# mLSTM head output: normaliser folded into the RMS norm, with the work of the "m", "o" and "z" steps redistributed between ScalarE and VectorE

A Trainium2 kernel in raw Bass, reviewed for correctness before it was run.

## The reference

~~~python
import numpy as np
import jax
import jax.numpy as jnp
from jax import lax
D_MODEL = 1024
BATCH = 1
SEQ = 512
DEPTH = 2
DEC_BATCH = 8
DEC_SEQ = 4
PAST_LEN = 4096
PAGE_SIZE = 128
HG_HEADS = 4
HG_DK = 128
HG_DV = 128
GLA_HEADS = 4
GLA_DK = 64
GLA_DV = 128
GLA_RANK = 16
GLA_GATE_NORM = 16.0
ML_HEADS = 4
ML_DK = 128
ML_DV = 128
N_BRANCH = 3
BRANCH_W = 512
D_FF = 2816
CHUNK = 64
EPS = 1e-6
NEG_BIG = -1e30
_SPLIT_SIZES = (
    HG_HEADS * HG_DK, HG_HEADS * HG_DK, HG_HEADS * HG_DV, HG_HEADS * HG_DV,
    GLA_HEADS * GLA_DK, GLA_HEADS * GLA_DK, GLA_HEADS * GLA_DV, GLA_HEADS * GLA_DV,
    GLA_RANK,
    ML_HEADS * ML_DK, ML_HEADS * ML_DK, ML_HEADS * ML_DV, ML_HEADS * ML_DV,
    ML_HEADS, ML_HEADS,
    N_BRANCH * D_MODEL,
)
D_IN = int(sum(_SPLIT_SIZES))
_SPLIT_IDX = [int(v) for v in np.cumsum(_SPLIT_SIZES)[:-1]]
kernel_name = "hybrid_hgrn2_gla_mlstm_macaron_step"
def rmsnorm(x, g):
    xf = x.astype(jnp.float32)
    y = xf * lax.rsqrt(jnp.mean(xf * xf, axis=-1, keepdims=True) + EPS)
    return (y * g.astype(jnp.float32)).astype(x.dtype)
def head_rmsnorm(o, g):
    return o * lax.rsqrt(jnp.mean(o * o, axis=-1, keepdims=True) + EPS) * g.astype(jnp.float32)
def split_heads(t, h):
    b, l, _ = t.shape
    return t.reshape(b, l, h, -1).transpose(0, 2, 1, 3)
def merge_heads(t):
    b, h, l, d = t.shape
    return t.transpose(0, 2, 1, 3).reshape(b, l, h * d)
def chunk_len(length):
    return CHUNK if length % CHUNK == 0 else length
def to_chunks(t, c):
    b, h, l = t.shape[:3]
    t = t.reshape((b, h, l // c, c) + t.shape[3:])
    return jnp.moveaxis(t, 2, 0)
def from_chunks(t):
    t = jnp.moveaxis(t, 0, 2)
    b, h, n, c = t.shape[:4]
    return t.reshape((b, h, n * c) + t.shape[4:])
def gated_linear_scan(q, k, v, logf, s0):
    c = chunk_len(q.shape[2])
    tri = jnp.tril(jnp.ones((c, c), dtype=bool))
    def step(s, inp):
        qc, kc, vc, gc = inp
        b = jnp.cumsum(gc, axis=2)
        diff = b[:, :, :, None, :] - b[:, :, None, :, :]
        decay = jnp.exp(jnp.where(tri[:, :, None], diff, NEG_BIG))
        att = jnp.einsum('bhtd,bhsd,bhtsd->bhts', qc, kc, decay)
        o = (jnp.einsum('bhts,bhsv->bhtv', att, vc)
             + jnp.einsum('bhtd,bhdv->bhtv', qc * jnp.exp(b), s))
        b_end = b[:, :, -1:, :]
        s_new = (jnp.exp(b_end[:, :, 0, :])[..., None] * s
                 + jnp.einsum('bhsd,bhsv->bhdv', kc * jnp.exp(b_end - b), vc))
        return s_new, o
    s_fin, o = lax.scan(step, s0, (to_chunks(q, c), to_chunks(k, c), to_chunks(v, c), to_chunks(logf, c)))
    return from_chunks(o), s_fin
def mlstm_scan(q, k, v, logi, logf, c0, n0, m0):
    c = chunk_len(q.shape[2])
    tri = jnp.tril(jnp.ones((c, c), dtype=bool))
    def step(carry, inp):
        cst, n, m = carry
        qc, kc, vc, ic, fc = inp
        b = jnp.cumsum(fc, axis=-1)
        log_d = jnp.where(tri, b[..., :, None] - b[..., None, :] + ic[..., None, :], NEG_BIG)
        inter = b + m[..., None]
        m_t = jnp.maximum(inter, jnp.max(log_d, axis=-1))
        d = jnp.exp(log_d - m_t[..., None])
        w_inter = jnp.exp(inter - m_t)
        qk = jnp.einsum('bhtd,bhsd->bhts', qc, kc) * d
        num = (jnp.einsum('bhts,bhsv->bhtv', qk, vc)
               + w_inter[..., None] * jnp.einsum('bhtd,bhdv->bhtv', qc, cst))
        den = jnp.sum(qk, axis=-1) + w_inter * jnp.einsum('bhtd,bhd->bht', qc, n)
        h = num / jnp.maximum(jnp.abs(den), jnp.exp(-m_t))[..., None]
        m_new = m_t[..., -1]
        w_s = jnp.exp(b[..., -1:] - b + ic - m_new[..., None])
        carry_decay = jnp.exp(b[..., -1] + m - m_new)
        c_new = carry_decay[..., None, None] * cst + jnp.einsum('bhs,bhsd,bhsv->bhdv', w_s, kc, vc)
        n_new = carry_decay[..., None] * n + jnp.einsum('bhs,bhsd->bhd', w_s, kc)
        return (c_new, n_new, m_new), h
    (c_f, n_f, m_f), h = lax.scan(
        step, (c0, n0, m0),
        (to_chunks(q, c), to_chunks(k, c), to_chunks(v, c), to_chunks(logi, c), to_chunks(logf, c)))
    return from_chunks(h), c_f, n_f, m_f
def swiglu_half(x, g, w_up, w_down):
    h = rmsnorm(x, g)
    gate, up = jnp.split(h @ w_up, 2, axis=-1)
    return x + 0.5 * ((jax.nn.silu(gate) * up) @ w_down)
def mixer(h, l, lb, p, st):
    dt = h.dtype
    f32 = lambda t: t.astype(jnp.float32)
    s_hg, s_gla, c_ml, n_ml, m_ml = [f32(s) for s in st]
    (hq, hf, hi, hg, gq, gk, gv, gg, glr, mq, mk, mv, mo, mi, mf, mg) = jnp.split(
        h @ p['w_in'][l], _SPLIT_IDX, axis=-1)
    zf = f32(hf)
    f_hg = lb + (1.0 - lb) * jax.nn.sigmoid(zf)
    log_f = jnp.log(f_hg)
    k_hg = (1.0 - lb) * jax.nn.sigmoid(-zf)
    o_hg, s_hg_new = gated_linear_scan(
        split_heads(jax.nn.silu(f32(hq)), HG_HEADS), split_heads(k_hg, HG_HEADS),
        split_heads(f32(hi), HG_HEADS), split_heads(log_f, HG_HEADS), s_hg)
    o_hg = merge_heads(head_rmsnorm(o_hg, p['hgrn_out_norm'][l])) * jax.nn.silu(f32(hg))
    log_a = jax.nn.log_sigmoid(f32(glr @ p['gla_w_gate_lr'][l]) + f32(p['gla_b_gate'][l])) / GLA_GATE_NORM
    o_gla, s_gla_new = gated_linear_scan(
        split_heads(f32(gq) * (GLA_DK ** -0.5), GLA_HEADS), split_heads(f32(gk), GLA_HEADS),
        split_heads(f32(gv), GLA_HEADS), split_heads(log_a, GLA_HEADS), s_gla)
    o_gla = merge_heads(head_rmsnorm(o_gla, p['gla_out_norm'][l])) * jax.nn.silu(f32(gg))
    logi = (f32(mi) + f32(p['mlstm_b_i'][l])).transpose(0, 2, 1)
    logfm = jax.nn.log_sigmoid(f32(mf) + f32(p['mlstm_b_f'][l])).transpose(0, 2, 1)
    h_ml, c_new, n_new, m_new = mlstm_scan(
        split_heads(f32(mq), ML_HEADS), split_heads(f32(mk) * (ML_DK ** -0.5), ML_HEADS),
        split_heads(f32(mv), ML_HEADS), logi, logfm, c_ml, n_ml, m_ml)
    o_ml = merge_heads(head_rmsnorm(h_ml, p['mlstm_out_norm'][l])) * jax.nn.sigmoid(f32(mo))
    b_, l_, _ = h.shape
    branches = jnp.stack([o_hg, o_gla, o_ml], axis=2).astype(dt)
    proj = jnp.einsum('blcw,cwd->blcd', branches, p['w_branch'][l])
    gates = jax.nn.sigmoid(mg).reshape(b_, l_, N_BRANCH, D_MODEL)
    merged = jnp.einsum('blcd,blcd->bld', gates, proj)
    y = merged @ p['w_out'][l]
    return y, (s_hg_new, s_gla_new, c_new, n_new, m_new)
def trunk(x, states, p):
    lb_soft = jax.nn.softmax(p['hgrn_lb_raw'].astype(jnp.float32), axis=0)
    lb_all = jnp.cumsum(lb_soft, axis=0) - lb_soft[0]
    outs = ([], [], [], [], [])
    for l in range(DEPTH):
        x = swiglu_half(x, p['ffn1_norm'][l], p['ffn1_w_up'][l], p['ffn1_w_down'][l])
        y, st = mixer(rmsnorm(x, p['mix_norm'][l]), l, lb_all[l], p, tuple(s[l] for s in states))
        x = x + y
        x = swiglu_half(x, p['ffn2_norm'][l], p['ffn2_w_up'][l], p['ffn2_w_down'][l])
        for acc, s in zip(outs, st):
            acc.append(s)
    return rmsnorm(x, p['final_norm']), tuple(jnp.stack(a) for a in outs)
def setup_inputs(seed: int = 0) -> dict:
    key = jax.random.key(seed)
    ks = jax.random.split(key, 32)
    nrm = lambda k, shape, scale: jax.random.normal(k, shape, jnp.float32) * scale
    gain = lambda k, shape: 1.0 + nrm(k, shape, 0.02)
    hd = (DEPTH, DEC_BATCH)
    return {
        "x_prompt": nrm(ks[0], (BATCH, SEQ, D_MODEL), 1.0),
        "x_sample": nrm(ks[1], (DEC_BATCH, DEC_SEQ, D_MODEL), 1.0),
        "state_hgrn": nrm(ks[2], hd + (HG_HEADS, HG_DK, HG_DV), 0.5),
        "state_gla": nrm(ks[3], hd + (GLA_HEADS, GLA_DK, GLA_DV), 1.0),
        "state_mlstm_C": nrm(ks[4], hd + (ML_HEADS, ML_DK, ML_DV), 0.5),
        "state_mlstm_n": nrm(ks[5], hd + (ML_HEADS, ML_DK), 0.5),
        "state_mlstm_m": nrm(ks[6], hd + (ML_HEADS,), 1.0),
        "ffn1_norm": gain(ks[7], (DEPTH, D_MODEL)),
        "ffn1_w_up": nrm(ks[8], (DEPTH, D_MODEL, 2 * D_FF), D_MODEL ** -0.5),
        "ffn1_w_down": nrm(ks[9], (DEPTH, D_FF, D_MODEL), D_FF ** -0.5),
        "mix_norm": gain(ks[10], (DEPTH, D_MODEL)),
        "w_in": nrm(ks[11], (DEPTH, D_MODEL, D_IN), D_MODEL ** -0.5),
        "hgrn_lb_raw": nrm(ks[12], (DEPTH, HG_HEADS * HG_DK), 0.1),
        "hgrn_out_norm": gain(ks[13], (DEPTH, HG_DV)),
        "gla_w_gate_lr": nrm(ks[14], (DEPTH, GLA_RANK, GLA_HEADS * GLA_DK), GLA_RANK ** -0.5),
        "gla_b_gate": nrm(ks[15], (DEPTH, GLA_HEADS * GLA_DK), 0.1),
        "gla_out_norm": gain(ks[16], (DEPTH, GLA_DV)),
        "mlstm_b_i": nrm(ks[17], (DEPTH, ML_HEADS), 0.1),
        "mlstm_b_f": jnp.linspace(3.0, 6.0, ML_HEADS, dtype=jnp.float32)[None, :] + nrm(ks[18], (DEPTH, ML_HEADS), 0.1),
        "mlstm_out_norm": gain(ks[19], (DEPTH, ML_DV)),
        "w_branch": nrm(ks[20], (DEPTH, N_BRANCH, BRANCH_W, D_MODEL), BRANCH_W ** -0.5),
        "w_out": nrm(ks[21], (DEPTH, D_MODEL, D_MODEL), D_MODEL ** -0.5),
        "ffn2_norm": gain(ks[22], (DEPTH, D_MODEL)),
        "ffn2_w_up": nrm(ks[23], (DEPTH, D_MODEL, 2 * D_FF), D_MODEL ** -0.5),
        "ffn2_w_down": nrm(ks[24], (DEPTH, D_FF, D_MODEL), D_FF ** -0.5),
        "final_norm": gain(ks[25], (D_MODEL,)),
    }
def reference(x_prompt, x_sample, state_hgrn, state_gla, state_mlstm_C, state_mlstm_n, state_mlstm_m,
              ffn1_norm, ffn1_w_up, ffn1_w_down, mix_norm, w_in, hgrn_lb_raw, hgrn_out_norm,
              gla_w_gate_lr, gla_b_gate, gla_out_norm, mlstm_b_i, mlstm_b_f, mlstm_out_norm,
              w_branch, w_out, ffn2_norm, ffn2_w_up, ffn2_w_down, final_norm):
    p = dict(ffn1_norm=ffn1_norm, ffn1_w_up=ffn1_w_up, ffn1_w_down=ffn1_w_down, mix_norm=mix_norm,
             w_in=w_in, hgrn_lb_raw=hgrn_lb_raw, hgrn_out_norm=hgrn_out_norm,
             gla_w_gate_lr=gla_w_gate_lr, gla_b_gate=gla_b_gate, gla_out_norm=gla_out_norm,
             mlstm_b_i=mlstm_b_i, mlstm_b_f=mlstm_b_f, mlstm_out_norm=mlstm_out_norm,
             w_branch=w_branch, w_out=w_out, ffn2_norm=ffn2_norm, ffn2_w_up=ffn2_w_up,
             ffn2_w_down=ffn2_w_down, final_norm=final_norm)
    bp = (DEPTH, BATCH)
    zero_states = (
        jnp.zeros(bp + (HG_HEADS, HG_DK, HG_DV), jnp.float32),
        jnp.zeros(bp + (GLA_HEADS, GLA_DK, GLA_DV), jnp.float32),
        jnp.zeros(bp + (ML_HEADS, ML_DK, ML_DV), jnp.float32),
        jnp.zeros(bp + (ML_HEADS, ML_DK), jnp.float32),
        jnp.zeros(bp + (ML_HEADS,), jnp.float32),
    )
    y_prompt, ps = trunk(x_prompt, zero_states, p)
    y_sample, ss = trunk(x_sample, (state_hgrn, state_gla, state_mlstm_C, state_mlstm_n, state_mlstm_m), p)
    return (y_prompt, y_sample, ps[0], ps[1], ps[2], ps[3], ps[4], ss[0], ss[1], ss[2], ss[3], ss[4])
_drawn_inputs = setup_inputs
def setup_inputs(seed=0):
    import zlib
    import numpy as np
    out = dict(_drawn_inputs(seed))
    spreads = {}
    factors = {'ffn1_norm': 2.777,
     'hgrn_out_norm': 17.89,
     'gla_out_norm': 20.216,
     'mlstm_out_norm': 23.489,
     'ffn2_norm': 5.245,
     'final_norm': 7.84}
    for name, (base, spread) in spreads.items():
        noise = np.random.default_rng([zlib.crc32(name.encode()), seed]).standard_normal(out[name].shape)
        drawn = base * np.exp(spread * noise) if base else spread * noise
        out[name] = jnp.asarray(drawn.astype(out[name].dtype))
    for name, factor in factors.items():
        out[name] = (out[name] * factor).astype(out[name].dtype)
    return out
~~~

## The kernel before

This version passed the check below.

Parts that the change does not touch are left out, as marked.

~~~python
import numpy as np
from contextlib import ExitStack
import concourse.bass as bass
from concourse import mybir
F32, F32R, U8 = mybir.dt.float32, mybir.dt.float32r, mybir.dt.uint8
ALU = mybir.AluOpType
ACT = mybir.ActivationFunctionType
P = 128
D_MODEL, D_FF, DEPTH = 1024, 2816, 2
SEQ, DEC_B, DEC_T = 512, 8, 4
SMP = DEC_B * DEC_T
TOK = SEQ + SMP
HALF = TOK // 2
KT = D_MODEL // P
HEADS, CH = 4, 128
NCH = SEQ // CH
LEVELS = 7
S_LEVELS = 2
EPS = 1e-6
FF_BLOCK = 8
FF_TILES = D_FF // P
FF_LAST = FF_TILES - 2 * FF_BLOCK
FFN_TILES = 2 * FF_TILES + 3 * KT
HQ, HF, HI, HG, SMALL, GQ, GK, GV, GG = 0, 4, 8, 12, 16, 17, 19, 21, 25
MIX_TILES = 102
MIX_PIECES = 90
MIX_T0 = MIX_P0 = FFN_TILES
FFN2_T0, FFN2_P0 = MIX_T0 + MIX_TILES, MIX_P0 + MIX_PIECES
TILES, PIECES = FFN2_T0 + FFN_TILES, FFN2_P0 + FFN_TILES
G0, B0, ML, G1, B1, G2, B2, WO = (29, 29), (37, 37), (45, 41), (61, 57), (69, 65), (77, 69), (85, 77), (93, 81)
ONE = 1
RING = 2
RAW = 2
assert TILES % 2 == 0 and PIECES % 2 == 0 and RING == RAW == 2
PG = {"next ffn1": 0, "mix": 8, "ffn2": 16}
P_HN, P_BG, P_BI, P_BF, P_LR = 24, 27, 29, 30, 31
NPAR = P_LR + 256
C_ID, C_DIAG, C_NEG = 0, 128, 256
C_NEGS = C_NEG + 128
C_SEL = C_NEGS + 32
C_BM = C_SEL + 512
NCONST = C_BM + 8
def scan_steps(br):
    if br < 2:
        s = [(("v", br, 0), 2), (("v", br, 1), 2), (("d", br, 0), 2), (("d", br, 1), 4)]
        s += [(("lv", br, l), 7) for l in range(1, LEVELS + 1)]
        s += [(("k", br, 0), 3), (("k", br, 1), 1), (("u", br, 0), 7)]
    else:
        s = [(("v", br, 0), 2), (("v", br, 1), 2)] + [(("a", br, h), 6) for h in range(HEADS)]
        s += [(("k", br, 0), 7), (("k", br, 1), 2), (("u", br, 0), 7), (("un", br, 0), 5), (("ns", br, 0), 1)]
    for h in range(HEADS):
        s += [(("m", br, h), 3)] if br == 2 else []
        s += [(("o", br, h), 8 if br == 2 else 4), (("z", br, h), 8)]
    return s
def weave(tiles, steps, keep=2):
    out, n, spent = [], 0, 0
    parts = []
    for t in tiles:
        parts += [("part", t[1], 0), ("tile", t[1], 1)] if t[0] == "tile" else [t]
    total = sum(w for _, w in steps)
    for s, w in steps:
        out.append(s)
        spent += w
        upto = round(spent * (len(parts) - keep) / total)
        out += parts[n:upto]
        n = upto
    return out + parts[n:]
def mixer_order():
# ... lines 69 to 79 left out
ORDER = mixer_order()
ONE_SIDED = ("tile", "part", "branch", "out", "stab", "exps")
STEP_NO = {s: i for i, s in enumerate([s for s in ORDER if s[0] not in ONE_SIDED])}
NSTEPS = len(STEP_NO)
# ... lines 84 to 88 left out
class Chain:
    def __init__(self, eng, sem):
        self.eng, self.sem, self.base, self.n = eng, sem, ONE, 0
    def did(self, ins):
        ins.then_inc(self.sem, 1)
        self.n += 1
    def sync(self):
        self.eng.wait_ge(self.sem, self.base + self.n)
    def link(self, ins):
        self.did(ins)
        self.sync()
    def loop(self, reg, per):
        outer = Chain(self.eng, self.sem)
# ... lines 102 to 104 left out
    def end(self, outer, per, times):
        self.sync()
        assert self.n <= per, self.n
        if self.n < per:
            self.eng.sem_inc(self.sem, per - self.n)
        self.base, self.n = outer.base, outer.n + per * times
def build(nc, wst, xT, par_d, lb_d, const_d, lvm_d, fg_d, st_h, st_g, st_c, st_n, st_m,
          yT, p_h, p_g, p_c, p_n, s_h, s_g, s_c, s_n, s_m, x_keep):
    ctx = ExitStack()
    with ctx:
# ... lines 115 to 123 left out
        X, _ = sb("X", [P, KT, TOK])
        Hh, _ = sb("Hh", [P, KT, TOK], F32R)
        Hl, _ = sb("Hl", [P, KT, TOK], F32R)
        raw, _ = sb("raw", [P, RAW, 1024])
        Wh, _ = sb("Wh", [P, RING, 1024], F32R)
        Wl, _ = sb("Wl", [P, RING, 1024], F32R)
        const, _ = sb("const", [P, NCONST])
        ones, _ = sb("ones", [P, P])
        par, _ = sb("par", [P, NPAR])
        parL, _ = sb("parL", [P, DEPTH, 31])
        lvm, _ = sb("lvm", [P, LEVELS * P], U8)
        lbs, _ = sb("lbs", [P, DEPTH, 4])
        lbc, _ = sb("lbc", [P, 8])
        lbt, _ = sb("lbt", [P, 24])
        fg, _ = sb("fg", [P, KT])
        epsc, _ = sb("epsc", [P, 1])
        tmp, tmp_at = sb("tmp", [P, 6, TOK])
        vblk, _ = sb("vblk", [SMP, 1024], at=tmp_at + 3 * TOK * 4)
        dec, _ = sb("dec", [P, HEADS, NCH])
        decs, _ = sb("decs", [P, HEADS, DEC_B])
        wrow, _ = sb("wrow", [P, TOK])
        colG, _ = sb("colG", [P, 16])
        colW, _ = sb("colW", [P, 16])
        colS, _ = sb("colS", [SMP, 8])
        nst, nst_at = sb("nst", [SMP + HEADS, P])
        nS, _ = sb("nS", [P, SMP])
        nP, _ = sb("nP", [P, HEADS, NCH])
        nO, _ = sb("nO", [P, SMP + HEADS])
        nOt, _ = sb("nOt", [SMP + HEADS, P], at=nst_at)
        m0, _ = sb("m0", [HEADS, DEC_B])
        mO, _ = sb("mO", [HEADS, 1 + DEC_B])
        mch, _ = sb("mch", [HEADS, 1 + NCH])
        arena = top[0]
        setA, a_at = sb("setA", [P, 16, TOK])
# ... lines 158 to 172 left out
        SETS = [setA, setB, setA]
# ... lines 174 to 177 left out
        KB = [kbuf[:, :, :], R1[1][:, 2:4, :], R1[2]]
        KTOK = [R1[0], R1[1][:, 0:2, :], kbuf[:, :, :]]
        OB = [R1[0], kbuf[:, :, :], kbuf[:, :, :]]
        OH = [oh[0], oh[1], oh[0]]
        OL = [olo[0], olo[1], olo[0]]
        dps = [ctx.enter_context(nc.psum_tensor(f"dense{i}", [P, 2, 512], F32)) for i in range(2)]
        SA = ctx.enter_context(nc.psum_tensor("SA", [P, 2, 512], F32))
        SB = ctx.enter_context(nc.psum_tensor("SB", [P, 2, 512], F32))
        def sem(name):
            return ctx.enter_context(nc.semaphore(name))
# ... lines 188 to 203 left out
        x_read = sem("x_read")
        la_1, la_2, la_3 = sem("la_1"), sem("la_2"), sem("la_3")
        lr_used = sem("lr_used")
        pe_step, dve_step, act_step = sem("pe_step"), sem("dve_step"), sem("act_step")
        step_began = sem("step_began")
        split_began = sem("split_began")
        dve_began = sem("dve_began")
        row_x = sem("row_x")
        row_y = sem("row_y")
        row_e = sem("row_e")
        st_upd = sem("st_upd")
        m_in = sem("m_in")
        st_in = [sem("st_in0"), sem("st_in1")]
        st_out = [sem("st_out0"), sem("st_out1")]
        st_mem = sem("st_mem")
        d_exp, e_exp, d_abs = sem("d_exp"), sem("e_exp"), sem("d_abs")
        h_rs, h_of, h_hi, h_lo = sem("h_rs"), sem("h_of"), sem("h_hi"), sem("h_lo")
        br_sig = sem("br_sig")
        mg_f, mg_hi, mg_lo = sem("mg_f"), sem("mg_hi"), sem("mg_lo")
        x_back = sem("x_back")
        y_ready, y_out = sem("y_ready"), sem("y_out")
        out_sem = sem("out_sem")
        ident = const[:, C_ID:C_ID + 128]
        diag = const[:, C_DIAG:C_DIAG + 128]
        def mask(l):
            return lvm[:, (l - 1) * P:l * P]
        def halves(ap):
            return ap.rearrange("p (a b) -> p a b", a=2)
        def f32(ap):
            return ap.bitcast(F32)
        def kt(br, h):
# ... lines 235 to 237 left out
        block = ctx.enter_context(nc.Block())
        @block.sync
        def _(sp):
            sp.sem_inc(raw_free, RAW)
# ... lines 242 to 246 left out
        def _(pool):
            pool.sem_inc(w_used, RING - 1)
            with pool.Fori(0, DEPTH * PIECES // 2) as it:
                for j in range(2):
                    pool.wait_ge(raw_in[j], it * 16 + 16)
                    pool.wait_ge(w_used, it * 2 + (j + 1))
                    pool.sem_inc(split_began, 1)
                    pool.tensor_scalar(Wh[:, j, :], raw[:, j, :], 1.0, 0.0, ALU.mult, ALU.add).then_inc(glink, 1)
                    pool.wait_ge(glink, it * 4 + (2 * j + 1))
                    pool.tensor_tensor(Wl[:, j, :], raw[:, j, :], f32(Wh[:, j, :]), ALU.subtract).then_inc(glink, 1)
# ... lines 257 to 260 left out
        def _(pe):
            def dense(p, t, ring, slot, use, hi, lo, k0, nk, first=None, part=None):
# ... lines 263 to 265 left out
                for k in range(nk) if part is None else range(part * nk // 2, (part + 1) * nk // 2):
# ... lines 267 to 269 left out
                    for n, (w, x) in enumerate(((Wh, hi), (Wh, lo), (Wl, hi))):
                        for a in range(2):
                            mm = pe.matmul(dps[slot][:, a, 0:HALF], w[:, ring, w0:w0 + 128],
                                           x[:, k, a * HALF:(a + 1) * HALF],
                                           start=(k == 0 and n == 0), stop=(k == nk - 1 and n == 2))
# ... lines 275 to 320 left out
            def step(L, s):
# ... lines 322 to 327 left out
                Q, K, V = R0[br], KB[br], R2[br]
# ... lines 329 to 453 left out
                elif kind == "z":
# ... lines 455 to 462 left out
                    for a in range(2):
                        mm = pe.matmul(SA[:, a, 0:HALF], ones[:, :], tmp[:, 2, a * HALF:(a + 1) * HALF],
                                       start=True, stop=True)
                mm.then_inc(pe_step, 1)
# ... lines 467 to 487 left out
                    tile(L, WO[0] + m, Hh, Hl, first=(mg_lo, L * KT) if m == 0 else None)
                pe.wait_ge(tile_done, ONE + L * TILES + (FFN2_T0 - 1))
                pe.sem_inc(w_used, 1)
                pe.sem_inc(tile_done, 1)
                ffn(L, FFN2_T0, FFN2_P0, L * 3 + 2, 1)
            rms(3 * DEPTH)
        @block.scalar
        def _(act):
            ch = Chain(act, alink)
            act.sem_inc(alink, ONE)
            act.sem_inc(act_step, ONE)
            act.sem_inc(slot_free[0], ONE)
            def act_norm(n, L=None):
                act.wait_ge(rms_sum, n + 1)
                ch.sync()
                ch.link(act.activation(halves(tmp[:, 2, :]), SB[:, :, 0:HALF], ACT.Ln, bias=epsc[:, :],
                                       scale=1.0 / D_MODEL))
                act.activation(tmp[:, 2, :], tmp[:, 2, :], ACT.Exp, scale=-0.5).then_inc(rs_ready, 1)
                if L is None:
                    return
                for k in range(KT):
                    act.wait_ge(norm_h, L * KT + (k + 1))
                    act.activation(Hh[:, k, :], tmp[:, k % 2, :], ACT.Copy).then_inc(norm_hi, 1)
            def ffn(L, t0, norm_no, which):
                act_norm(norm_no)
                for b, nf in enumerate((FF_BLOCK, FF_BLOCK, FF_LAST)):
                    off = b * 24
                    with act.Fori(0, nf // 2) as i:
                        for j in range(2):
                            f = L * (2 * FF_TILES) + (which * FF_TILES + b * FF_BLOCK + j) + i * 2
                            use = L * (TILES // 2) + ((t0 + off) // 2 + j + 1) + i * 2
# ... lines 519 to 521 left out
                            act.activation(Ah[:, bass.ds(i * 2 + j, 1), :], tmp[:, j:j + 1, :],
                                           ACT.Copy).then_inc(ffn_hi, 1)
                if which:
                    for m in range(KT):
                        use = L * (TILES // 2) + (t0 + off + 2 * nf + m) // 2 + 1
                        scaled_hi(Hh, m, 0, m % 2, use)
            def scaled_hi(dst, m, g0, slot, use):
                act.wait_ge(slot_free[slot], ONE + use)
                act.activation(dst[:, m, :], X[:, m, :], ACT.Copy,
                               scale=par[:, g0 + m:g0 + m + 1]).then_inc(norm_hi, 1)
            def tile_wait(L, t):
                act.wait_ge(tile_done, ONE + L * TILES + (MIX_T0 + t + 1))
            def tile(L, t):
                slot = (MIX_T0 + t) % 2
                ps = dps[slot][:, :, 0:HALF]
                free = slot_free[slot]
                if t in range(HQ, HF) or t in range(HG, SMALL) or t in range(GG, G0[0]):
                    tile_wait(L, t)
                    act.wait_ge(free, ONE + L * (TILES // 2) + (MIX_T0 + t) // 2)
                    act.activation(halves(tmp[:, t % 2, :]), ps, ACT.Sigmoid).then_inc(sig_done, 1)
                elif t in range(HF, HI):
                    tile_wait(L, t)
                    act.activation(halves(R1[0][:, t - HF, :]), ps, ACT.Sigmoid).then_inc(sig_done, 1)
                    act.activation(halves(kbuf[:, t - HF, :]), ps, ACT.Sigmoid, scale=-1.0).then_inc(free, 1)
                elif t in range(GQ, GK):
                    tile_wait(L, t)
                    for e in range(2):
                        ins = act.activation(halves(R0[1][64 * e:64 * e + 64, 2 * (t - GQ) + e, :]),
                                             dps[slot][64 * e:64 * e + 64, :, 0:HALF], ACT.Copy, scale=0.125)
                        ch.did(ins)
                    ch.sync()
                    act.sem_inc(free, 1)
                elif t in range(HI, HG) or t in range(GK, GG) or t in range(ML[0], ML[0] + 12):
# ... lines 555 to 562 left out
                    else:
                        u = t - ML[0]
                        dst = (R0, R1, R2)[u // 4][2][:, u % 4, :]
                        if u // 4 == 1:
                            scale = float(P) ** -0.5
                    act.activation(halves(dst), ps, ACT.Copy, scale=scale).then_inc(free, 1)
                elif t in range(ML[0] + 12, G1[0]):
                    tile_wait(L, t)
                    act.activation(halves(R3[2][:, t - ML[0] - 12, :]), ps, ACT.Sigmoid).then_inc(free, 1)
                elif t >= G0[0]:
                    m = [t - g[0] for g in (G0, G1, G2) if 0 <= t - g[0] < KT][0]
                    tile_wait(L, t)
                    act.activation(halves(gates[:, m, :]), ps, ACT.Sigmoid).then_inc(free, 1)
            def dma_state(L, i, store):
                if i < 4:
# ... lines 578 to 592 left out
            def step(L, s):
# ... lines 594 to 596 left out
                act.wait_ge(pe_step, ONE + no + 1)
                ch.sync()
                if kind == "rows":
                    act.wait_ge(la_1, L + 1)
                    for i in range(2):
                        ch.did(act.activation(halves(setB[:, 4 + i, :]), (SA, SB)[i][:, :, 0:HALF], ACT.Abs,
                                              bias=par[:, P_BG + i:P_BG + i + 1]))
                    ch.did(act.activation(rows[0:4, 2, :], rows[0:4, 1, :], ACT.Abs,
                                          bias=par[0:4, P_BF:P_BF + 1]))
                    ch.sync()
                    ch.link(act.activation(setB[:, 6:8, :], setB[:, 4:6, :], ACT.Exp, scale=-1.0))
                    act.activation(setB[:, 6:8, :], setB[:, 6:8, :], ACT.Ln, bias=1.0).then_inc(la_2, 1)
                    act.wait_ge(la_3, L * 1 + 1)
                    ch.did(act.activation(setB[:, 4:6, :], setB[:, 4:6, :], ACT.Exp, scale=1.0 / 16))
                    ch.link(act.activation(rows[0:4, 2, :], rows[0:4, 2, :], ACT.Exp, scale=-1.0))
                    act.activation(rows[0:4, 2, :], rows[0:4, 2, :], ACT.Ln, bias=1.0).then_inc(row_y, 1)
                elif kind == "v":
                    ch.did(act.activation(V[:, 2 * h:2 * h + 2, 0:SEQ], SA[:, :, :], ACT.Copy))
                    ch.did(act.activation(vts[:, 2 * h:2 * h + 2, :].rearrange("p a b -> p (a b)"),
                                          SB[0:SMP, 0, 0:2 * P], ACT.Copy))
                elif kind == "a":
                    act.wait_ge(d_exp, (L * HEADS + h) + 1)
                    act.activation(att[:, h, 0:SEQ], att[:, h, 0:SEQ], ACT.Exp).then_inc(e_exp, 1)
                    act.activation(att[0:SMP, h, SEQ:TOK], att[0:SMP, h, SEQ:TOK], ACT.Exp).then_inc(e_exp, 1)
                elif kind == "k":
                    nt = 2 if br == 1 else 4
                    if h == 0:
                        for i in range(nt):
                            src = (SA, SB)[i // 2]
                            if br == 2:
                                for c in range(NCH):
                                    cs = slice(c * CH, (c + 1) * CH)
                                    ch.did(act.activation(Tk[:, i, cs], src[:, i % 2, cs], ACT.Copy,
                                                          scale=colW[:, c * 4 + i:c * 4 + i + 1]))
                            elif i % 2 == 0:
                                ch.did(act.activation(Tk[:, i:i + 2, 0:SEQ], src[:, :, :], ACT.Copy))
                    elif br == 2:
                        for i in range(nt):
                            ch.did(act.activation(kts[:, i, :], SA[0:SMP, 0, i * P:(i + 1) * P], ACT.Copy,
                                                  scale=colS[:, 4 + i:5 + i]))
                    else:
                        ch.did(act.activation(kts[:, 0:nt, :].rearrange("p a b -> p (a b)"),
                                              SA[0:SMP, 0, 0:nt * P], ACT.Copy))
                elif kind == "ns":
                    ch.link(act.activation(nOt[:, :], SA[0:SMP + HEADS, 0, 0:P], ACT.Copy))
                    act.dma_start(s_n[L, :, :], nOt[0:SMP, :]).then_inc(out_sem, 16)
                    act.dma_start(p_n[L, :, :], nOt[SMP:SMP + HEADS, :]).then_inc(out_sem, 16)
                elif kind == "m":
                    ch.did(act.activation(tmp[:, 3, 0:SEQ], SA[:, 0, :], ACT.Copy))
                    ch.did(act.activation(tmp[:, 3, SEQ:TOK], SA[:, 1, 0:SMP], ACT.Copy))
                elif kind == "o":
                    if h == 0:
                        act.wait_ge(dve_step, ONE + L * NSTEPS + (STEP_NO[("u", br, 0)] + 1))
                        for i in range(2 if br == 1 else 4):
                            dst = (p_h, p_g, p_c)[br]
                            act.dma_start(dst[L, i, :, :], K[:, i, 3 * CH:4 * CH]).then_inc(out_sem, 16)
                    if br == 2:
                        act.activation(tmp[:, 5, 0:SEQ], SB[:, 0, :], ACT.Abs).then_inc(d_abs, 1)
                        act.activation(tmp[:, 5, SEQ:TOK], SB[:, 1, 0:SMP], ACT.Abs).then_inc(d_abs, 1)
                    if br < 2:
                        ch.did(act.activation(O[:, h, 0:SEQ], SA[:, 0, :], ACT.Copy))
                        ch.did(act.activation(O[:, h, SEQ:TOK], SA[:, 1, 0:SMP], ACT.Copy))
                        ch.did(act.activation(tmp[:, 2, 0:SEQ], SA[:, 0, :], ACT.Square))
                        ch.did(act.activation(tmp[:, 2, SEQ:TOK], SA[:, 1, 0:SMP], ACT.Square))
                    n = st_no(br, h)
                    if 0 < n < 9 and (br != 1 or h % 2 == 0):
                        act.wait_ge(st_out[(n - 1) % 2], L * 80 + 16 * ((n - 1) // 2 + 1))
                        dma_state(L, n + 1, False)
                elif kind == "z":
                    idx = L * 12 + (br * 4 + h)
                    ch.link(act.activation(halves(tmp[:, 5, :]), SA[:, :, 0:HALF], ACT.Ln, bias=epsc[:, :],
                                           scale=1.0 / P))
                    act.activation(tmp[:, 5, :], tmp[:, 5, :], ACT.Exp, scale=-0.5).then_inc(h_rs, 1)
                    act.wait_ge(h_of, idx + 1)
                    act.activation(OH[br][:, h, :], O[:, h, :], ACT.Copy).then_inc(h_hi, 1)
                    if br != 1 or h % 2 == 1:
                        act.wait_ge(st_upd, idx + 1)
                        dma_state(L, st_no(br, h), True)
                ch.sync()
                act.sem_inc(act_step, 1)
            act.dma_start(parL[:, :, :], par_d).then_inc(par_in, 16)
            for i in range(4):
                act.dma_start(X[:, 2 * i:2 * i + 2, :], xT[:, 2 * i:2 * i + 2, :]).then_inc(x_in[i], 16)
            act.dma_start(const[:, :], const_d).then_inc(consts_in, 16)
            act.dma_start(kbuf[:, 0:2, 0:448], lvm_d).then_inc(consts_in, 16)
            act.dma_start(lbt[:, 0:8], lb_d).then_inc(consts_in, 16)
            act.dma_start(fg[:, :], fg_d).then_inc(consts_in, 16)
            act.wait_ge(par_in, 16)
            for m in range(KT):
                act.wait_ge(x_in[m // 2], 16)
                act.activation(Hh[:, m, :], X[:, m, :], ACT.Copy,
                               scale=parL[:, DEPTH - 1, m:m + 1]).then_inc(norm_hi, 1)
            act.wait_ge(const_ready, 1)
            act.activation(lbt[:, 8:16], lbt[:, 8:16], ACT.Exp).then_inc(const_ready, 1)
            with act.Fori(0, DEPTH) as L:
# ... lines 692 to 698 left out
                for s in ORDER:
# ... lines 700 to 705 left out
                    elif s[0] == "out":
                        act.dma_start(s_m[L, :, :], mO[:, :]).then_inc(out_sem, 16)
                        for m in range(KT):
                            act.wait_ge(mg_f, (L * KT + m) + 1)
                            act.activation(Hh[:, m, :], X[:, m, :], ACT.Copy).then_inc(mg_hi, 1)
                        act.wait_ge(mg_lo, (L + 1) * KT)
                        act.wait_ge(x_read, L * 32 + 16)
# ... lines 713 to 731 left out
        def _(dve):
# ... lines 733 to 736 left out
            TT, TS, STT = dve.tensor_tensor, dve.tensor_scalar, dve.scalar_tensor_tensor
# ... lines 738 to 761 left out
            def ffn(L, t0, norm_no, which):
# ... lines 763 to 765 left out
                for b, nf in enumerate((FF_BLOCK, FF_BLOCK, FF_LAST)):
                    off = b * 24
                    with dve.Fori(0, nf // 2) as i:
                        for j in range(2):
                            use = L * (TILES // 2) + ((t0 + off) // 2 + j + 1) + i * 2
                            f = L * (2 * FF_TILES) + (which * FF_TILES + b * FF_BLOCK + j) + i * 2
                            dve.wait_ge(tile_done, ONE + L * TILES + (t0 + off + 2 * j + 1) + i * 4)
                            TT(halves(tmp[:, 4 + j, :]), dps[0][:, :, 0:HALF], rs, ALU.mult).then_inc(slot_free[0], 1)
                            dve.wait_ge(tile_done, ONE + L * TILES + (t0 + off + 2 * j + 2) + i * 4)
                            TT(halves(tmp[:, j, :]), dps[1][:, :, 0:HALF], rs, ALU.mult).then_inc(slot_free[1], 1)
                            dve.wait_ge(slot_free[1], ONE + use)
                            dve.wait_ge(silu_done, f + 1)
# ... lines 778 to 781 left out
                    if b < 2:
                        with dve.Fori(0, 2) as i:
                            for j in range(4):
                                dve.wait_ge(tile_done, ONE + L * TILES + (t0 + off + 2 * nf + j + 1) + i * 4)
                                xs = X[:, bass.ds(i * 4 + j, 1), :].rearrange("p a (b c) -> p (a b) c", b=2)
                                STT(xs, dps[j % 2][:, :, 0:HALF], 0.5, xs, ALU.mult,
                                    ALU.add).then_inc(slot_free[j % 2], 1)
                ssq_start()
                for m in range(KT):
                    t = t0 + off + 2 * nf + m
                    dve.wait_ge(tile_done, ONE + L * TILES + (t + 1))
                    STT(halves(X[:, m, :]), dps[m % 2][:, :, 0:HALF], 0.5, halves(X[:, m, :]), ALU.mult,
                        ALU.add).then_inc(slot_free[m % 2], 1)
                    dve.wait_ge(slot_free[m % 2], ONE + L * (TILES // 2) + (t // 2 + 1))
                    square_sum(slice(m, m + 1))
# ... lines 797 to 800 left out
            def tile(L, t):
# ... lines 802 to 806 left out
                if t in silu_no:
# ... lines 808 to 815 left out
                    dst = (R0[0][:, t, :] if t < HF else R3[0][:, t - HG, :] if t < SMALL
                           else R3[1][:, t - GG, :])
                    TT(halves(dst), ps, halves(tmp[:, t % 2, :]), ALU.mult).then_inc(free, 1)
                elif t == SMALL:
                    dve.wait_ge(tile_done, ONE + L * TILES + (g + 1))
# ... lines 821 to 885 left out
            def qkt_update(br, l):
# ... lines 887 to 890 left out
                T = R1[br] if br == 0 else R1[1][:, 0:2, :]
# ... lines 892 to 904 left out
            def step(L, s):
# ... lines 906 to 934 left out
                elif kind == "lv":
# ... lines 936 to 956 left out
                    if h == LEVELS:
                        T = R1[br][:, 0:nt, :]
                        ch.did(dve.tensor_copy(dec[:, 0:nt, :], T[:, :, 0:SEQ:CH]))
                        ch.did(dve.tensor_copy(decs[:, 0:nt, :], T[:, :, SEQ:TOK:DEC_T]))
                elif kind == "a":
                    for c in range(NCH):
                        cs = slice(c * CH, (c + 1) * CH)
                        ch.did(STT(att[:, h, cs], SA[:, 0, cs], colG[:, c * 4 + h:c * 4 + h + 1],
                                   const[:, C_NEG:C_NEG + 128], ALU.add, ALU.min))
                    ch.did(STT(att[0:SMP, h, SEQ:TOK], SB[0:SMP, 0, 0:32], colS[:, h:h + 1],
                               const[0:SMP, C_NEGS:C_NEGS + 32], ALU.add, ALU.min))
                    ch.sync()
                    dve.sem_inc(d_exp, 1)
                    ch.did(TT(Q[:, h, 0:SEQ], Q[:, h, 0:SEQ], SB[:, 1, :], ALU.mult))
                    ch.did(TT(Q[:, h, SEQ:TOK], Q[:, h, SEQ:TOK], SB[:, 0, 64:96], ALU.mult))
                    ch.did(dve.tensor_copy(dec[:, h, :], SB[:, 1, CH - 1:SEQ:CH]))
                    ch.did(dve.tensor_copy(decs[:, h, :], SB[:, 0, 64 + DEC_T - 1:96:DEC_T]))
                    dve.wait_ge(e_exp, (L * HEADS + h) * 2 + 2)
                    ch.did(TT(att[:, h, 0:SEQ], att[:, h, 0:SEQ], SA[:, 1, :], ALU.mult))
                    ch.did(TT(att[0:SMP, h, SEQ:TOK], att[0:SMP, h, SEQ:TOK], SB[0:SMP, 0, 32:64], ALU.mult))
                elif kind == "u":
                    for i in range(nt):
                        ch.did(dve.tensor_copy(K[:, i, 0:CH], (SA, SB)[i // 2][:, i % 2, 0:CH]))
                    for c in range(1, NCH):
                        ch.sync()
                        for i in range(nt):
                            cs, ps = slice(c * CH, (c + 1) * CH), slice((c - 1) * CH, c * CH)
                            ch.did(STT(K[:, i, cs], K[:, i, ps], dec[:, i, c:c + 1],
                                       (SA, SB)[i // 2][:, i % 2, cs], ALU.mult, ALU.add))
                elif kind == "un":
                    U = SA[:, 0, 0:16].rearrange("p (h c) -> p h c", c=4)
                    ch.link(dve.tensor_copy(nP[:, :, 0:1], U[:, :, 0:1]))
                    for c in range(1, NCH):
                        ch.link(TT(nP[:, :, c:c + 1], nP[:, :, c - 1:c], dec[:, :, c:c + 1], ALU.mult))
                        ch.link(TT(nP[:, :, c:c + 1], nP[:, :, c:c + 1], U[:, :, c:c + 1], ALU.add))
                    v = nO[:, 0:SMP].rearrange("p (b h) -> p b h", h=4)
                    ch.link(TT(v, nS[:, :].rearrange("p (b h) -> p b h", h=4),
                               decs[:, :, :].rearrange("p h b -> p b h"), ALU.mult))
                    ch.link(TT(v, v, SA[:, 0, 64:96].rearrange("p (h b) -> p b h", b=8), ALU.add))
                    ch.did(dve.tensor_copy(nO[:, SMP:SMP + HEADS], nP[:, :, NCH - 1]))
                elif kind == "m":
                    for c in range(1, NCH):
                        cs = slice(c * CH, (c + 1) * CH)
                        ch.did(TS(tmp[:, 5, cs], Q[:, h, cs], nP[:, h, c - 1:c], None, ALU.mult))
                    ch.did(TT(tmp[:, 5, SEQ:TOK].rearrange("p (b t) -> p b t", t=DEC_T),
                              Q[:, h, SEQ:TOK].rearrange("p (b t) -> p b t", t=DEC_T),
                              nS[:, h:SMP:4].unsqueeze(2).to_broadcast([P, DEC_B, DEC_T]), ALU.mult))
                elif kind == "o":
                    if br == 2:
                        nb = tmp[:, 3, :]
                        dve.wait_ge(d_abs, (L * HEADS + h) * 2 + 2)
                        ch.link(TT(nb, nb, tmp[:, 5, :], ALU.max))
                        ch.link(dve.reciprocal(nb, nb))
                        ch.did(TT(O[:, h, 0:SEQ], SA[:, 0, :], nb[:, 0:SEQ], ALU.mult))
                        ch.did(TT(O[:, h, SEQ:TOK], SA[:, 1, 0:SMP], nb[:, SEQ:TOK], ALU.mult))
                        ch.sync()
                        ch.did(TT(tmp[:, 2, :], O[:, h, :], O[:, h, :], ALU.mult))
                    ch.did(TT(vblk[:, :].rearrange("p (b v) -> p b v", v=P),
                              vts[:, h, :].unsqueeze(1).to_broadcast([SMP, DEC_B, P]),
                              const[0:SMP, C_BM:C_BM + 8].unsqueeze(2).to_broadcast([SMP, DEC_B, P]), ALU.mult))
                elif kind == "z":
                    sl = slice(64 * (h % 2), 64 * (h % 2) + 64) if br == 1 else slice(0, P)
                    n = 64 if br == 1 else P
                    st = sst[st_no(br, h) % 2]
                    ch.link(TT(st[sl], st[sl],
                               decs[sl, kt(br, h), :].unsqueeze(2).to_broadcast([n, DEC_B, P]), ALU.mult))
                    TT(st[sl].rearrange("p (a b) v -> p a (b v)", a=2),
                       st[sl].rearrange("p (a b) v -> p a (b v)", a=2), SB[sl, :, :], ALU.add).then_inc(st_upd, 1)
                    idx = L * 12 + (br * 4 + h)
                    dve.wait_ge(h_rs, idx + 1)
                    ch.link(STT(O[:, h, :], O[:, h, :], par[:, P_HN + br:P_HN + br + 1], tmp[:, 5, :],
                                ALU.mult, ALU.mult))
                    TT(O[:, h, :], O[:, h, :], R3[br][:, h, :], ALU.mult).then_inc(h_of, 1)
                    dve.wait_ge(h_hi, idx + 1)
                    TT(OL[br][:, h, :], O[:, h, :], f32(OH[br][:, h, :]), ALU.subtract).then_inc(h_lo, 1)
                    dve.wait_ge(h_lo, idx + 1)
                ch.sync()
                dve.sem_inc(dve_step, 1)
            def branch(L, br, m):
# ... lines 1036 to 1042 left out
                dst = X if br == 0 else gates
                TT(halves(dst[:, m, :]), dps[slot][:, :, 0:HALF], halves(gates[:, m, :]),
                   ALU.mult).then_inc(slot_free[slot], 1)
                if br:
                    dve.wait_ge(slot_free[slot], ONE + L * (TILES // 2) + (g // 2 + 1))
                    ins = TT(X[:, m, :], X[:, m, :], gates[:, m, :], ALU.add)
                    if br == 1:
                        ch.did(ins)
                    else:
                        ins.then_inc(mg_f, 1)
                        if m:
                            merged_lo(L, m - 1)
                        if m == KT - 1:
                            merged_lo(L, m)
            def merged_lo(L, m):
                dve.wait_ge(mg_hi, (L * KT + m) + 1)
                TT(Hl[:, m, :], X[:, m, :], f32(Hh[:, m, :]), ALU.subtract).then_inc(mg_lo, 1)
            ch.did(dve.memset(ones[:, :], 1.0))
            ch.did(dve.memset(epsc[:, :], EPS))
            ch.did(dve.memset(wrow[:, :], 0.0))
            dve.wait_ge(par_in, 16)
            ssq_start()
            for m in range(KT):
                dve.wait_ge(x_in[m // 2], 16)
                square_sum(slice(m, m + 1))
                if m == KT - 1:
                    ssq_end()
                scaled_lo(Hl, Hh, m, parL[:, DEPTH - 1, m:m + 1], 0)
            dve.wait_ge(consts_in, 64)
            a, b = lbt[:, 0:4], lbt[:, 4:8]
            ch.did(dve.tensor_copy(lvm[:, :].rearrange("p (a b) -> p a b", a=2), kbuf[:, 0:2, 0:448]))
            ch.link(TT(lbt[:, 16:20], a, b, ALU.max))
            ch.did(TT(lbt[:, 8:12], a, lbt[:, 16:20], ALU.subtract))
            ch.did(TT(lbt[:, 12:16], b, lbt[:, 16:20], ALU.subtract))
            ch.sync()
            dve.sem_inc(const_ready, 1)
            dve.wait_ge(const_ready, 2)
            ch.link(TT(lbt[:, 16:20], lbt[:, 8:12], lbt[:, 12:16], ALU.add))
            ch.link(dve.reciprocal(lbt[:, 16:20], lbt[:, 16:20]))
            ch.did(TT(lbt[:, 8:12], lbt[:, 8:12], lbt[:, 16:20], ALU.mult))
            ch.did(TT(lbt[:, 12:16], lbt[:, 12:16], lbt[:, 16:20], ALU.mult))
            ch.sync()
            ch.link(TT(lbs[:, 1, :], lbt[:, 8:12], lbt[:, 12:16], ALU.add))
            ch.did(TT(lbs[:, 0, :], lbt[:, 8:12], lbt[:, 8:12], ALU.subtract))
            ch.did(TT(lbs[:, 1, :], lbs[:, 1, :], lbt[:, 8:12], ALU.subtract))
            ch.sync()
            with dve.Fori(0, DEPTH) as L:
                outer = ch.loop(L, 1024)
                ch.did(dve.tensor_copy(par[:, 0:31].unsqueeze(1), parL[:, bass.ds(L, 1), :]))
                ch.did(dve.tensor_copy(par[0:16, P_LR:NPAR], const[96:112, bass.ds(L * 256 + C_SEL, 256)]))
                ch.did(dve.tensor_copy(lbc[:, 0:4].unsqueeze(1), lbs[:, bass.ds(L, 1), :]))
                ch.sync()
                ch.did(TS(lbc[:, 4:8], lbc[:, 0:4], -1.0, 1.0, ALU.mult, ALU.add))
                ch.sync()
                ffn(L, 0, L * 3, 0)
                norm(L * 3 + 1, PG["mix"])
# ... lines 1099 to 1109 left out
                for m in range(KT):
                    g = MIX_T0 + WO[0] + m
                    dve.wait_ge(tile_done, ONE + L * TILES + (g + 1))
                    TT(halves(X[:, m, :]), dps[g % 2][:, :, 0:HALF], halves(X[:, m, :]),
                       ALU.add).then_inc(slot_free[g % 2], 1)
                    dve.wait_ge(slot_free[g % 2], ONE + L * (TILES // 2) + (g // 2 + 1))
                    square_sum(slice(m, m + 1))
# ... lines 1117 to 1194 left out
def kernel(**inputs):
# ... lines 1196 to 1227 left out
    args = [nc.dram_tensor(k, v.shape, mybir.dt.from_np(v.dtype), kind="ExternalInput").ap() for k, v in arrays.items()]
# ... lines 1229 to 1234 left out
    args += [nc.dram_tensor(k, s, F32, kind="ExternalOutput").ap() for k, s in outs.items()]
    args.append(nc.dram_tensor("x_keep", (P, KT, TOK), F32, kind="Internal").ap())
# ... lines 1237 to 1246 left out
~~~

## The change

The head RMS norm of num/D equals num · rsqrt(mean(num²) + EPS·D²), with D = max(|den|, exp(-m)). The mLSTM branch can therefore skip the reciprocal and the division. ScalarE squares the numerator, the denominator and the floor (the last two scaled by ROOT_EPS) and copies the numerator out of PSUM. VectorE only takes a max and an add, and it builds the block-diagonal `vblk` first, while ScalarE is still producing the squares. The "o" step gets a smaller weight in the weave because its VectorE part is shorter.

~~~diff
--- before.py
+++ after.py
@@ -16,8 +16,10 @@
 NCH = SEQ // CH
 LEVELS = 7
 S_LEVELS = 2
 EPS = 1e-6
+ROOT_EPS = 1e-3
+TINY = 1e-36
 FF_BLOCK = 8
 FF_TILES = D_FF // P
 FF_LAST = FF_TILES - 2 * FF_BLOCK
 FFN_TILES = 2 * FF_TILES + 3 * KT
@@ -49,9 +51,9 @@
         s = [(("v", br, 0), 2), (("v", br, 1), 2)] + [(("a", br, h), 6) for h in range(HEADS)]
         s += [(("k", br, 0), 7), (("k", br, 1), 2), (("u", br, 0), 7), (("un", br, 0), 5), (("ns", br, 0), 1)]
     for h in range(HEADS):
         s += [(("m", br, h), 3)] if br == 2 else []
-        s += [(("o", br, h), 8 if br == 2 else 4), (("z", br, h), 8)]
+        s += [(("o", br, h), 5 if br == 2 else 4), (("z", br, h), 8)]
     return s
 def weave(tiles, steps, keep=2):
     out, n, spent = [], 0, 0
     parts = []
@@ -135,9 +137,9 @@
         lbs, _ = sb("lbs", [P, DEPTH, 4])
         lbc, _ = sb("lbc", [P, 8])
         lbt, _ = sb("lbt", [P, 24])
         fg, _ = sb("fg", [P, KT])
-        epsc, _ = sb("epsc", [P, 1])
+        epsc, _ = sb("epsc", [P, 2])
         tmp, tmp_at = sb("tmp", [P, 6, TOK])
         vblk, _ = sb("vblk", [SMP, 1024], at=tmp_at + 3 * TOK * 4)
         dec, _ = sb("dec", [P, HEADS, NCH])
         decs, _ = sb("decs", [P, HEADS, DEC_B])
@@ -215,9 +217,10 @@
         m_in = sem("m_in")
         st_in = [sem("st_in0"), sem("st_in1")]
         st_out = [sem("st_out0"), sem("st_out1")]
         st_mem = sem("st_mem")
-        d_exp, e_exp, d_abs = sem("d_exp"), sem("e_exp"), sem("d_abs")
+        d_exp, e_exp = sem("d_exp"), sem("e_exp")
+        den_sq, num_sq = sem("den_sq"), sem("num_sq")
         h_rs, h_of, h_hi, h_lo = sem("h_rs"), sem("h_of"), sem("h_hi"), sem("h_lo")
         br_sig = sem("br_sig")
         mg_f, mg_hi, mg_lo = sem("mg_f"), sem("mg_hi"), sem("mg_lo")
         x_back = sem("x_back")
@@ -499,9 +502,9 @@
             act.sem_inc(slot_free[0], ONE)
             def act_norm(n, L=None):
                 act.wait_ge(rms_sum, n + 1)
                 ch.sync()
-                ch.link(act.activation(halves(tmp[:, 2, :]), SB[:, :, 0:HALF], ACT.Ln, bias=epsc[:, :],
+                ch.link(act.activation(halves(tmp[:, 2, :]), SB[:, :, 0:HALF], ACT.Ln, bias=epsc[:, 0:1],
                                        scale=1.0 / D_MODEL))
                 act.activation(tmp[:, 2, :], tmp[:, 2, :], ACT.Exp, scale=-0.5).then_inc(rs_ready, 1)
                 if L is None:
                     return
@@ -641,31 +644,35 @@
                     ch.link(act.activation(nOt[:, :], SA[0:SMP + HEADS, 0, 0:P], ACT.Copy))
                     act.dma_start(s_n[L, :, :], nOt[0:SMP, :]).then_inc(out_sem, 16)
                     act.dma_start(p_n[L, :, :], nOt[SMP:SMP + HEADS, :]).then_inc(out_sem, 16)
                 elif kind == "m":
-                    ch.did(act.activation(tmp[:, 3, 0:SEQ], SA[:, 0, :], ACT.Copy))
-                    ch.did(act.activation(tmp[:, 3, SEQ:TOK], SA[:, 1, 0:SMP], ACT.Copy))
+                    ch.did(act.activation(tmp[:, 3, 0:SEQ], SA[:, 0, :], ACT.Square, scale=ROOT_EPS))
+                    ch.did(act.activation(tmp[:, 3, SEQ:TOK], SA[:, 1, 0:SMP], ACT.Square, scale=ROOT_EPS))
                 elif kind == "o":
                     if h == 0:
                         act.wait_ge(dve_step, ONE + L * NSTEPS + (STEP_NO[("u", br, 0)] + 1))
                         for i in range(2 if br == 1 else 4):
                             dst = (p_h, p_g, p_c)[br]
                             act.dma_start(dst[L, i, :, :], K[:, i, 3 * CH:4 * CH]).then_inc(out_sem, 16)
                     if br == 2:
-                        act.activation(tmp[:, 5, 0:SEQ], SB[:, 0, :], ACT.Abs).then_inc(d_abs, 1)
-                        act.activation(tmp[:, 5, SEQ:TOK], SB[:, 1, 0:SMP], ACT.Abs).then_inc(d_abs, 1)
+                        act.activation(tmp[:, 5, 0:SEQ], SB[:, 0, :], ACT.Square, scale=ROOT_EPS).then_inc(den_sq, 1)
+                        act.activation(tmp[:, 5, SEQ:TOK], SB[:, 1, 0:SMP], ACT.Square,
+                                       scale=ROOT_EPS).then_inc(den_sq, 1)
+                        act.activation(tmp[:, 2, 0:SEQ], SA[:, 0, :], ACT.Square).then_inc(num_sq, 1)
+                        act.activation(tmp[:, 2, SEQ:TOK], SA[:, 1, 0:SMP], ACT.Square).then_inc(num_sq, 1)
+                    ch.did(act.activation(O[:, h, 0:SEQ], SA[:, 0, :], ACT.Copy))
+                    ch.did(act.activation(O[:, h, SEQ:TOK], SA[:, 1, 0:SMP], ACT.Copy))
                     if br < 2:
-                        ch.did(act.activation(O[:, h, 0:SEQ], SA[:, 0, :], ACT.Copy))
-                        ch.did(act.activation(O[:, h, SEQ:TOK], SA[:, 1, 0:SMP], ACT.Copy))
                         ch.did(act.activation(tmp[:, 2, 0:SEQ], SA[:, 0, :], ACT.Square))
                         ch.did(act.activation(tmp[:, 2, SEQ:TOK], SA[:, 1, 0:SMP], ACT.Square))
                     n = st_no(br, h)
                     if 0 < n < 9 and (br != 1 or h % 2 == 0):
                         act.wait_ge(st_out[(n - 1) % 2], L * 80 + 16 * ((n - 1) // 2 + 1))
                         dma_state(L, n + 1, False)
                 elif kind == "z":
                     idx = L * 12 + (br * 4 + h)
-                    ch.link(act.activation(halves(tmp[:, 5, :]), SA[:, :, 0:HALF], ACT.Ln, bias=epsc[:, :],
+                    ch.link(act.activation(halves(tmp[:, 5, :]), SA[:, :, 0:HALF], ACT.Ln,
+                                           bias=epsc[:, 1:2] if br == 2 else epsc[:, 0:1],
                                            scale=1.0 / P))
                     act.activation(tmp[:, 5, :], tmp[:, 5, :], ACT.Exp, scale=-0.5).then_inc(h_rs, 1)
                     act.wait_ge(h_of, idx + 1)
                     act.activation(OH[br][:, h, :], O[:, h, :], ACT.Copy).then_inc(h_hi, 1)
@@ -1001,20 +1008,17 @@
                     ch.did(TT(tmp[:, 5, SEQ:TOK].rearrange("p (b t) -> p b t", t=DEC_T),
                               Q[:, h, SEQ:TOK].rearrange("p (b t) -> p b t", t=DEC_T),
                               nS[:, h:SMP:4].unsqueeze(2).to_broadcast([P, DEC_B, DEC_T]), ALU.mult))
                 elif kind == "o":
-                    if br == 2:
-                        nb = tmp[:, 3, :]
-                        dve.wait_ge(d_abs, (L * HEADS + h) * 2 + 2)
-                        ch.link(TT(nb, nb, tmp[:, 5, :], ALU.max))
-                        ch.link(dve.reciprocal(nb, nb))
-                        ch.did(TT(O[:, h, 0:SEQ], SA[:, 0, :], nb[:, 0:SEQ], ALU.mult))
-                        ch.did(TT(O[:, h, SEQ:TOK], SA[:, 1, 0:SMP], nb[:, SEQ:TOK], ALU.mult))
-                        ch.sync()
-                        ch.did(TT(tmp[:, 2, :], O[:, h, :], O[:, h, :], ALU.mult))
                     ch.did(TT(vblk[:, :].rearrange("p (b v) -> p b v", v=P),
                               vts[:, h, :].unsqueeze(1).to_broadcast([SMP, DEC_B, P]),
                               const[0:SMP, C_BM:C_BM + 8].unsqueeze(2).to_broadcast([SMP, DEC_B, P]), ALU.mult))
+                    if br == 2:
+                        nb = tmp[:, 3, :]
+                        dve.wait_ge(den_sq, (L * HEADS + h) * 2 + 2)
+                        ch.link(TT(nb, nb, tmp[:, 5, :], ALU.max))
+                        dve.wait_ge(num_sq, (L * HEADS + h) * 2 + 2)
+                        ch.did(TT(tmp[:, 2, :], tmp[:, 2, :], nb, ALU.add))
                 elif kind == "z":
                     sl = slice(64 * (h % 2), 64 * (h % 2) + 64) if br == 1 else slice(0, P)
                     n = 64 if br == 1 else P
                     st = sst[st_no(br, h) % 2]
@@ -1057,9 +1061,10 @@
             def merged_lo(L, m):
                 dve.wait_ge(mg_hi, (L * KT + m) + 1)
                 TT(Hl[:, m, :], X[:, m, :], f32(Hh[:, m, :]), ALU.subtract).then_inc(mg_lo, 1)
             ch.did(dve.memset(ones[:, :], 1.0))
-            ch.did(dve.memset(epsc[:, :], EPS))
+            ch.did(dve.memset(epsc[:, 0:1], EPS))
+            ch.did(dve.memset(epsc[:, 1:2], TINY))
             ch.did(dve.memset(wrow[:, :], 0.0))
             dve.wait_ge(par_in, 16)
             ssq_start()
             for m in range(KT):
~~~

## The check

The check is the build for the chip, then a run in the instruction-level simulator with its race detector on. The run must end, and the outputs must be finite and agree with the reference within bounds. The ways it can end:

A. it passes
B. a data race: two accesses to the same memory (SBUF, PSUM or DRAM) that nothing orders, a PSUM bank conflict among them
C. a semaphore race: a wait that different increments can meet, or an increment or clear that is not ordered with a wait and can change what the wait sees
D. deadlock or hang: instructions wait on each other for ever, whether the build finds the cycle, the simulator stops, or the run times out
E. NaN or inf turns up in an output or on the way
F. wrong values: finite, but they differ from the reference by more than the check allows
G. a read of memory that was never written or still holds another tile's data, or an access out of bounds
H. the build refuses the kernel: no space, an operand or instruction that the hardware rules do not allow, or a check of the builder such as low-precision accumulation
I. the chip stops the program with an error

## The review, before the run

**Algebra and numerics.** Squaring commutes with the max of two non-negative values, and ROOT_EPS² = 1e-6 = EPS. The ones-matmul sums num² + EPS·D² over 128 partitions and `scale=1.0 / P` turns that into the mean, given D is the same on every partition. TINY = 1e-36 is a normal fp32 value and only guards Ln(0). m_t is at least i_t, so the floor exp(-m_t) stays moderate. No overflow is expected.

**Semaphores.** `den_sq` and `num_sq` each get two increments per (L, h), all from ScalarE. The wait `(L * HEADS + h) * 2 + 2` needs both increments of that head. No other engine raises them, so a partial count cannot satisfy the wait.

**tmp[:, 2, :].** ScalarE writes it and VectorE adds in place after `num_sq`. VectorE then runs `ch.sync()` and raises `dve_step`, which should gate the "z" matmul. ScalarE already wrote this slot in "o" for the other two branches. Safe.

**O and PSUM.** O for this branch is `kbuf`, which also held the token-major K read in "u", an earlier step. VectorE no longer reads SA in "o", so ScalarE is the only reader of SA and SB there. The "z" step still splits SA to ScalarE and SB to VectorE. Safe.

**epsc.** Column 1 is set before the loop, many chain syncs before the first mLSTM "z". Safe.

**Chains and weave.** ScalarE gains two `ch.did` per mLSTM head, eight per layer; its budget is not shown but is probably loose. The new weight moves tiles between steps for all engines through the shared ORDER.

**tmp[:, 3, :] against vblk: the least trusted place.** `vblk` is declared `sb("vblk", [SMP, 1024], at=tmp_at + 3 * TOK * 4)`. One tmp slot is 544·4 = 2176 bytes. vblk takes 4096 bytes on partitions 0–31 from byte 6528 to 10624 of `tmp`. That is all of slot 3 and most of slot 4; slot 5 starts at 10880 and is clear.

Slot 3 is also `nb`. ScalarE writes the squared floor there in "m", and VectorE uses it in "o" through `nb = tmp[:, 3, :]`.

The old order was compatible with the alias. `nb` was read by the max, the reciprocal and the two O products, then came `ch.sync()`, and only later was vblk written. The new order issues `ch.did(TT(vblk[:, :]...` first and then `ch.link(TT(nb, nb, tmp[:, 5, :], ALU.max))`.

Between them stands only `dve.wait_ge(den_sq, ...)`. ScalarE raises that semaphore, and it says nothing about vblk's completion. `ch.did` increments the chain without waiting.

The max therefore reads and rewrites 544 floats on each of 32 partitions that the previous VectorE instruction has just written, with nothing ordering the two. The Trainium skill's VectorE page says the drain does not make a same-engine read-after-write safe. This kernel treats such pairs as hazards throughout, through `ch.link`, `ch.sync` and VectorE waiting on its own `h_lo`. The first mLSTM "o" step, head 0 of layer 0, already has the conflict.

A wait alone would not repair it. In strict order, the floor on partitions 0–31 is replaced by masked v values of order 1, against EPS·D² near 1e-6, and these enter the norm sum. The max then also overwrites the first 544 columns of vblk, clipping negative v, and "z" uses vblk for the sample state update. Without the race report, `y_prompt`, `y_sample` and `s_c` would still be wrong.

vblk has to be written after the last read of `nb` has completed, or one of the two needs other memory.

Chances: A 2%, B 79%, C 1%, D 1%, E 1%, F 14%, G 1%, H 1%, I 0%.

Forecast: B

## The result

The version read memory that it had not written, or went out of bounds.

~~~text
RuntimeError: Attempt to read data for sbuf tensor tmp_65 (id: 22) accessed memory that's potentially conflicting with
  - vblk_66 (line 125, 
~~~

## The repair

A later version passed the same check. Against the failing version:

~~~diff
--- before.py
+++ after.py
@@ -1003,27 +1003,27 @@
                     ch.did(dve.tensor_copy(nO[:, SMP:SMP + HEADS], nP[:, :, NCH - 1]))
                 elif kind == "m":
                     for c in range(1, NCH):
                         cs = slice(c * CH, (c + 1) * CH)
                         ch.did(TS(tmp[:, 5, cs], Q[:, h, cs], nP[:, h, c - 1:c], None, ALU.mult))
                     ch.did(TT(tmp[:, 5, SEQ:TOK].rearrange("p (b t) -> p b t", t=DEC_T),
                               Q[:, h, SEQ:TOK].rearrange("p (b t) -> p b t", t=DEC_T),
                               nS[:, h:SMP:4].unsqueeze(2).to_broadcast([P, DEC_B, DEC_T]), ALU.mult))
                 elif kind == "o":
-                    ch.did(TT(vblk[:, :].rearrange("p (b v) -> p b v", v=P),
-                              vts[:, h, :].unsqueeze(1).to_broadcast([SMP, DEC_B, P]),
-                              const[0:SMP, C_BM:C_BM + 8].unsqueeze(2).to_broadcast([SMP, DEC_B, P]), ALU.mult))
                     if br == 2:
                         nb = tmp[:, 3, :]
                         dve.wait_ge(den_sq, (L * HEADS + h) * 2 + 2)
                         ch.link(TT(nb, nb, tmp[:, 5, :], ALU.max))
                         dve.wait_ge(num_sq, (L * HEADS + h) * 2 + 2)
-                        ch.did(TT(tmp[:, 2, :], tmp[:, 2, :], nb, ALU.add))
+                        ch.link(TT(tmp[:, 2, :], tmp[:, 2, :], nb, ALU.add))
+                    ch.did(TT(vblk[:, :].rearrange("p (b v) -> p b v", v=P),
+                              vts[:, h, :].unsqueeze(1).to_broadcast([SMP, DEC_B, P]),
+                              const[0:SMP, C_BM:C_BM + 8].unsqueeze(2).to_broadcast([SMP, DEC_B, P]), ALU.mult))
                 elif kind == "z":
                     sl = slice(64 * (h % 2), 64 * (h % 2) + 64) if br == 1 else slice(0, P)
                     n = 64 if br == 1 else P
                     st = sst[st_no(br, h) % 2]
                     ch.link(TT(st[sl], st[sl],
                                decs[sl, kt(br, h), :].unsqueeze(2).to_broadcast([n, DEC_B, P]), ALU.mult))
                     TT(st[sl].rearrange("p (a b) v -> p a (b v)", a=2),
                        st[sl].rearrange("p (a b) v -> p a (b v)", a=2), SB[sl, :, :], ALU.add).then_inc(st_upd, 1)
                     idx = L * 12 + (br * 4 + h)
~~~

## Which parts matter

Each of these was run through the same check:

- only the part of the repair at lines 1012 to 1014 (from `ch.did(TT(vblk[:, :].rearrange("p (b v) -> p b v", v=P),`) of the failing version: read memory that it had not written, or went out of bounds ("RuntimeError: Attempt to read data for sbuf tensor vblk_66 (id: 23) accessed memory that's potentially conflicting with /   - tmp_65 (line 125, ")
- only the part of the repair at lines 1020 to 1020 (from `ch.did(TT(tmp[:, 2, :], tmp[:, 2, :], nb, ALU.add))`) of the failing version: failed with a data race ("RaceCondition: Single-core race (core 0) / WRITE(vblk_66) without proper synchronization with prior op WRITE(vblk_66) which is DVE instruction #332, but this WRITE is only synchronized with DVE instructions through #330. / Prior Instruction I-13327 : DVE TensorTensor wait:S[dlink]>=R[DVE_tmp_13315] out=[dt.float32@vblk_66_set:[[1024, 32], [1, 1024]]] in=[dt.float32@vts_85_set:[[512, 32], [0, 8], [1, 128]], dt.float32@const_55_set+928:[[936, 32], [1, 8], [0, 128]]] op=AluOpType.mult  update:S[dlink]++1")

## Why

**The alias.** `vblk, _ = sb("vblk", [SMP, 1024], at=tmp_at + 3 * TOK * 4)` lays `vblk` over `tmp`. A slot of `tmp` is 544·4 = 2176 bytes. On partitions 0–31, `vblk` covers `tmp` bytes 6528 to 10624: all of slot 3 and most of slot 4. Slot 3 is also `nb = tmp[:, 3, :]`.

**The order of events in an mLSTM head.**
1. In "m", ScalarE writes the squared floor into `tmp[:, 3, ...]`.
2. In "o", VectorE first issues `ch.did(TT(vblk[:, :]...`. On 32 partitions the bytes of slot 3 now hold `vblk` data and the floor is gone.
3. VectorE passes `dve.wait_ge(den_sq, ...)` and issues `ch.link(TT(nb, nb, tmp[:, 5, :], ALU.max))`. This reads `nb` through `tmp`.

The simulator refuses that read: "Attempt to read data for sbuf tensor tmp_65 ... potentially conflicting with - vblk_66". In the earlier version, the max, the reciprocal and both products had read `nb`, and a `ch.sync()` had passed, before `vblk` was written. The two uses then took turns with the bytes.

The message is cut off and names no instruction. That the max is the reader is inferred: in the code shown, it is the first read of slot 3 after the moved write. Both messages about conflicting tensors give line 125, for two different tensors, so that line cannot mark the access.

**The repair.** It puts the `vblk` write back behind the last use of `nb`. This is a cure: the max and the add read the real floor, and "z" gets an undamaged `vblk`. Two parts make up the move.

- Removing the early write alone fails. No "o" step then writes `vblk`, and a later read of `vblk_66` finds bytes that belong to `tmp_65`.
- Changing the last line alone adds the late write and keeps the early one. That run failed with a race between two writes of `vblk_66`. Where `br == 2`, a `ch.link` stands between the two writes. Where `br < 2`, nothing does, so the pair most likely comes from a step of another branch. The race belongs to the duplicated write and says nothing of the original fault.

Both parts are therefore needed, as the two halves of one move.

The change from `ch.did` to `ch.link` on the add makes the last read of `nb` complete before `vblk` overwrites it. It takes the place of the old `ch.sync()`. The late write with `ch.did` kept on the add was not run.

**Unconnected.** The Square activations, `ROOT_EPS`, `TINY`, the two columns of `epsc`, the counts of `den_sq` and `num_sq`, and the weave weight 5 are all unchanged in the version that passed.

**Not settled.** The failing order also has no chain wait between the `vblk` write and the max. Whether the detector would have reported that pair, across two tensor names, is not shown. Replacing the early `ch.did` with `ch.link` was not run. By the code, the max would still read `vblk` data.

## On a chip

By the code it would do harm. Even in strict order, the floor on partitions 0–31 is replaced by masked values of v that enter the norm sum, and the max then overwrites the first 544 columns of `vblk`, so the results would be wrong with no error needed. The Trainium skill's "VectorE: DVE Perf Modes" adds that a same-engine read after write without a semaphore can return stale data; no run of this version on a chip is shown.

## The review in hindsight

The review named the cause exactly: the alias, the reversed order and the two lines. It chose B and gave G 1%.

The sentence from which the wrong letter was drawn is "The max therefore reads and rewrites 544 floats on each of 32 partitions that the previous VectorE instruction has just written, with nothing ordering the two." That is true of the code; the error was to take the missing wait as the first thing to be reported. The same sentence already describes a read, through `tmp`, of bytes that now hold `vblk`'s data.

Its own next remark, "A wait alone would not repair it", pointed the same way. A wrong read that stays when the order is made strict is not a matter of a missing wait alone; here the bytes belonged to another tensor. It then carried that remark to wrong values ("Without the race report, `y_prompt`, `y_sample` and `s_c` would still be wrong") and passed over the simulator's refusal of a read of bytes that belong to another tile.

The declaration of `vblk` with `at=` gives two named tensors over one range. Asking which name last wrote the bytes the max reads would have pointed to G before any run.

## What to carry to other kernels

When instructions are reordered in code with hand-placed overlapping buffers, list every tensor declared over the same bytes. Check that each read goes through the tensor that wrote those bytes last.
If adding a wait would leave a read of overlapped bytes just as wrong, look for a fault of ownership, where the simulator can refuse the read itself; the cure here was to complete the uses of one tensor, with a wait, before the other is written.
Move a write as a whole: here, deleting the early copy alone and adding the late copy alone each failed in a new way.
